# A change to a kernel

A Trainium2 kernel in Tile. Each change is traced through the code before it is run; then its result is given, and at the end why.

## The inputs

From the reference program:

~~~python
D_MODEL = 2048
BATCH = 1
SEQ = 256
DEPTH = 2
N_MIXERS = 2
N_RET_LAYERS = (DEPTH + 1) // 2
N_MLA_LAYERS = DEPTH // 2
EPS = 1e-6
ROPE_BASE = 10000.0
BLOCK = 128
RET_HEADS = 8
RET_DK = D_MODEL // RET_HEADS
RET_DV = 2 * RET_DK
RET_WIDTH = RET_HEADS * RET_DV
RET_QK = RET_HEADS * RET_DK
RET_IN = 2 * RET_QK + 2 * RET_WIDTH
MLA_HEADS = 16
MLA_NOPE = 128
MLA_ROPE = 64
MLA_V = 128
MLA_Q_RANK = 512
MLA_KV_RANK = 512
MLA_WIDTH = MLA_HEADS * MLA_V
MLA_IN = MLA_Q_RANK + MLA_KV_RANK + MLA_ROPE + MLA_WIDTH
DEPTH_2 = 1
HEAD_DIM = 64
A_HEADS = 8
A_WIDTH = A_HEADS * HEAD_DIM
CHUNK = 128
B_WIDTH = 768
CONV_WIDTH = 3
DILATION_PATTERNS = ((128, 1), (512, 4), (2048, 16))
C_HEADS_PER_PATTERN = 4
C_HEADS = C_HEADS_PER_PATTERN * len(DILATION_PATTERNS)
C_WIDTH = C_HEADS * HEAD_DIM
D_MIX = A_WIDTH + B_WIDTH + C_WIDTH
PROJ_SIZES = (A_WIDTH, A_WIDTH, B_WIDTH, B_WIDTH, B_WIDTH, C_WIDTH, C_WIDTH, C_WIDTH)
D_IN_PROJ = sum(PROJ_SIZES)
D_FF = 4 * D_MODEL
def setup_inputs(seed=0):
    out = dict(first_inputs(seed))
    for name, value in second_inputs(seed + 1).items():
        if name != "x":
            out[name + "_2"] = value
    return out
def setup_inputs(seed=0):
    import zlib
    import numpy as np
    out = dict(_drawn_inputs(seed))
    spreads = {}
    factors = {'ada_b': 4.454,
     'ret_gn_g': 4.329,
     'mla_q_norm_g': 8.0,
     'mla_kv_norm_g': 8.0,
     'attn_norm_2': 2.737,
     'q_norm_2': 41.705,
     'k_norm_2': 38.638,
     'mlp_norm_2': 11.439,
     'sgu_b_2': 4.865}
    for name, (base, spread) in spreads.items():
        noise = np.random.default_rng([zlib.crc32(name.encode()), seed]).standard_normal(out[name].shape)
        drawn = base * np.exp(spread * noise) if base else spread * noise
        out[name] = jnp.asarray(drawn.astype(out[name].dtype))
    for name, factor in factors.items():
        out[name] = (out[name] * factor).astype(out[name].dtype)
    return out
~~~

## The kernel

This version passes the check below. Parts that the changes do not touch are left out, as marked.

~~~python
import math
from collections import deque
from contextlib import ExitStack
import numpy as np
import concourse.bass as bass
import concourse.tile as tile
from concourse import mybir
from concourse._compat import with_exitstack
F32 = mybir.dt.float32
BF16 = mybir.dt.bfloat16
F32R = mybir.dt.float32r
I32 = mybir.dt.int32
AF = mybir.ActivationFunctionType
# ... lines 14 to 20 stand in the diff
MT = 2
KT = D // P
EPS = 1e-6
NEG = -1e30
RH, RDK, RDV = 8, 256, 512
MH, NOPE, ROPE, MV = 16, 128, 64, 128
MLA_SCALE = (NOPE + ROPE) ** -0.5
CH, HD = 12, 64
DFF = 4 * D
TWO_PI = 2.0 * math.pi
MAGIC = 12582912.0
def _pi_parts():
    parts, rest = [], TWO_PI
    for _ in range(3):
        m, e = math.frexp(rest)
        p = math.floor(m * 256.0) / 256.0 * 2.0**e
        parts.append(p)
        rest -= p
    parts.append(float(np.float32(rest)))
    return parts
@with_exitstack
def tile_model(ctx: ExitStack, tc: tile.TileContext, A: dict, out: bass.AP):
    nc = tc.nc
    V, SC, G, PE, SY = nc.vector, nc.scalar, nc.gpsimd, nc.tensor, nc.sync
    const = ctx.enter_context(tc.tile_pool(name="const", bufs=1))
    raws = ctx.enter_context(tc.tile_pool(name="raws", bufs=6))
    wspl = ctx.enter_context(tc.tile_pool(name="wspl", bufs=3))
# ... lines 48 to 54 stand in the diff
        return psA.tile([P, MT, 512], F32, name=name, tag="acc")
    def tp_tile(name):
        return psT.tile([P, 512], F32, name=name, tag="tp")
    def mm_tile(name):
        return psT.tile([P, 512], F32, name=name, tag="mm")
# ... lines 60 to 143 stand in the diff
        return f"{s}_{uid[0]}"
    last_pe = [None]
    def in_order(ins):
        if last_pe[0] is not None:
            tc.add_manual_dep(ins.ins, last_pe[0].name,
                              mybir.DependencyInfo(mybir.DependencyClass.NoSync, mybir.DependencyReason.DATA),
                              reason="in_order")
        last_pe[0] = ins.ins
        return ins
    bg = deque()
    def bg_step(n=1):
        for _ in range(n):
            if bg:
                bg.popleft()()
    def split(dst, src, scale=None, n=None):
        hi, lo = dst[:, 0], dst[:, 1]
        if scale is None:
            SC.activation(hi, src, AF.Copy)
            V.tensor_tensor(out=lo, in0=src, in1=hi.bitcast(F32), op=ALU.subtract)
        else:
            SC.activation(hi, src, AF.Copy, scale=scale)
            V.scalar_tensor_tensor(out=lo, in0=src, scalar=scale, in1=hi.bitcast(F32),
                                   op0=ALU.mult, op1=ALU.subtract)
# ... lines 167 to 170 left out
        f(PE.matmul(o, ah, bh, start=start, stop=False))
        f(PE.matmul(o, ah, bl, start=False, stop=False))
        f(PE.matmul(o, al, bh, start=False, stop=stop))
    def gemm(acc, lhs, pieces, kts, ncols, first, last, bgn=0, kstep=2):
        i, nk = 0, len(kts)
        while i < nk:
# ... lines 177 to 179 left out
            raw = raws.tile([P, kstep, ncols], F32, name=nm("raw"), tag="raw")
            c0 = 0
            for w, lo_c, hi_c in pieces:
                SY.dma_start(
                    raw[:, :g, c0:c0 + hi_c - lo_c],
                    w[kts[i] * P:(kts[i] + g) * P, lo_c:hi_c].rearrange("(k p) n -> p k n", p=P))
                c0 += hi_c - lo_c
            ws = wspl.tile([P, 2, kstep, ncols], F32R, name=nm("ws"), tag="ws")
            split(ws[:, :, :g], raw[:, :g])
            for j in range(g):
                t, q = lhs(kts[i + j])
                for mt in range(MT):
                    m = slice(mt * P, (mt + 1) * P)
                    mm3(acc[:, mt, :ncols], (t[:, 0, q, m], t[:, 1, q, m]), (ws[:, 0, j], ws[:, 1, j]),
                        first and i + j == 0, last and i + j == nk - 1, order=False)
            i += g
            if bgn:
                bg_step(bgn)
    def lhs_of(tiles):
        return lambda kt: (tiles[kt // 4], kt % 4)
# ... lines 200 to 254 stand in the diff
        V.tensor_reduce(out=t, in_=stt, axis=AX.X, op=ALU.add)
        r = small.tile([P, MT], F32, name=nm(name), tag=name, bufs=1)
        rstd_of(r, t, 1.0 / D)
        return r
    def transposeT(src, nblk, name):
        views = []
        for b0 in range(0, nblk, 2):
            ps = tp_tile(nm(name))
            n = min(2, nblk - b0)
            for b in range(n):
                for mt in range(MT):
                    in_order(PE.transpose(ps[:, b * S + mt * P:b * S + (mt + 1) * P], src(b0 + b, mt), ident))
# ... lines 267 to 288 stand in the diff
        for b0, nb, ps in transposeT(lambda b, mt: xs[n][:, mt, b * P:(b + 1) * P], 4, "tp_u"):
            for b in range(nb):
                q = b0 + b
                split(t[:, :, q], ps[:, b * S:(b + 1) * S], scale=col[:, n * 4 + q:n * 4 + q + 1])
        return t
# ... lines 294 to 297 left out
    w_in = A["ret_w_in"][0]
    QK = RH * RDK
    def ret_pieces(h, which):
        if which == "qk":
            return [(w_in, h * RDK, (h + 1) * RDK), (w_in, QK + h * RDK, QK + (h + 1) * RDK)]
# ... lines 303 to 321 stand in the diff
            acc = acc_tile(nm("accp"))
            gemm(acc, lhs_of(hT), ret_pieces(*cw), kts, 512, True, True, bgn=per)
            if gi == 0:
                if ci % 2 == 0:
                    pt = heap.tile([P, 2, MT, 512], F32, name=nm("part"), tag="T")
                part_tiles[cw] = pt[:, ci % 2]
                SC.activation(part_tiles[cw], acc, AF.Copy)
            else:
                V.tensor_tensor(out=part_tiles[cw], in0=acc, in1=part_tiles[cw], op=ALU.add)
            if not emitted and not bg:
                emitted = True
                mod_hT(0, x, r0, nxt, hT)
        if not emitted:
# ... lines 335 to 345 stand in the diff
        ro = work.tile([P, MT, 512], F32, name=nm("rope"), tag="rope")
        for mt in range(MT):
            t = work.tile([P, 512], F32, name=nm("rt"), tag="tmp")
            t4 = t.rearrange("p (a b f) -> p a b f", a=2, b=2)
            o4 = ro[:, mt].rearrange("p (a f) -> p a f", f=P)
            V.tensor_tensor(out=o4, in0=src[:, mt].rearrange("p (a f) -> p a f", f=P),
                            in1=cosT[:, mt].unsqueeze(1).to_broadcast([P, 4, P]), op=ALU.mult)
            V.tensor_tensor(out=t.rearrange("p (a f) -> p a f", f=P), in0=src[:, mt].rearrange("p (a f) -> p a f", f=P),
                            in1=sinT[:, mt].unsqueeze(1).to_broadcast([P, 4, P]), op=ALU.mult)
            r4 = ro[:, mt].rearrange("p (a b f) -> p a b f", a=2, b=2)
            for b in range(2):
                V.tensor_tensor(out=r4[:, :, b], in0=r4[:, :, b], in1=t4[:, :, 1 - b],
                                op=ALU.add if b else ALU.subtract)
        qk = work.tile([P, 2, 4, S], F32R, name=nm("qkT"), tag="qkT")
        for b0, n, ps in transposeT(lambda b, mt: ro[:, mt, b * P:(b + 1) * P], 4, "tp_qk"):
            split(qk[:, :, b0:b0 + 2].rearrange("p h b s -> p h (b s)"), ps)
# ... lines 362 to 368 stand in the diff
        for j in range(2):
            a = lambda m: (qk[:, 0, 2 + j, m * P:(m + 1) * P], qk[:, 1, 2 + j, m * P:(m + 1) * P])
            mm3(ps[:, 0:256], a(0), (qk[:, 0, j], qk[:, 1, j]), j == 0, j == 1)
        for j in range(2):
            a = lambda m: (qk[:, 0, 2 + j, m * P:(m + 1) * P], qk[:, 1, 2 + j, m * P:(m + 1) * P])
            mm3(ps[:, 256:384], a(1), (qk[:, 0, j, P:S], qk[:, 1, j, P:S]), j == 0, j == 1)
        sf = work.tile([P, 384], F32, name=nm("sf"), tag="sf", bufs=2)
        V.tensor_tensor(out=sf[:, 0:S], in0=ps[:, 0:S], in1=dec, op=ALU.mult)
        V.tensor_tensor(out=sf[:, S:384], in0=ps[:, S:384], in1=dec[:, 0:P], op=ALU.mult)
        ss = work.tile([P, 2, 384], F32R, name=nm("ss"), tag="ss", bufs=2)
        split(ss, sf)
        return ss
    def ret_v(h, src):
        v = work.tile([P, 2, MT, 512], F32R, name=nm("v"), tag="v")
        split(v, src)
# ... lines 384 to 407 left out
        for b0, nb, ps in transposeT(lambda b, mt: y[:, mt, b * P:(b + 1) * P], 4, "tp_y"):
# ... lines 409 to 412 left out
    def proj(pieces, tiles, ncols=512, bgn=0, kts=None):
        acc = acc_tile(nm("acc"))
        gemm(acc, lhs_of(tiles), pieces, kts or list(range(KT)), ncols, True, True, bgn=bgn)
        return acc
    bgc = [0]
    def ret_head_part(h):
        dec = load_decay(h)
# ... lines 420 to 424 left out
    def ret_stage(h, stage, bgn=1):
# ... lines 426 to 435 left out
    def out_chunk(w, tiles, n, kts, bgn=0, g=None):
        acc = proj([(w, n * 512, (n + 1) * 512)], tiles, bgn=bgn, kts=kts)
# ... lines 438 to 445 left out
    for h in range(NPH):
        ret_head_part(h)
        if h < 3:
            which = ("qk", "v", "g")[h]
            acc = proj(ret_pieces(NPH, which), hT, bgn=1)
            if h % 2 == 0:
                pt4 = heap.tile([P, 2, MT, 512], F32, name=nm("part"), tag="T")
            part_tiles[NPH, which] = pt4[:, h % 2]
            SC.activation(part_tiles[NPH, which], acc, AF.Copy)
    ret_head_part(NPH)
    for n in range(4):
        out_chunk(w_o, yT, n, list(range(0, 16)), bgn=1, g=gate[0, n])
# ... lines 458 to 460 left out
    st1_ = stat_tile("st1")
    for n in range(4):
        out_chunk(w_o, yT, n, list(range(16, 32)), bgn=1, g=gate[0, n])
        add_stat(st1_, n, x[n])
    while bg:
        bg_step()
    r1 = finish_rstd(st1_, "r1")
# ... lines 468 to 475 stand in the diff
    cmask = work.tile([P, S], F32, name="cmask", tag="D", bufs=3)
    G.dma_start(cmask, A["k_mask"][3])
    def latent(c0, gcol):
# ... lines 479 to 485 stand in the diff
        cn = work.tile([P, MT, 512], F32, name=nm("cn"), tag="y")
        for mt in range(MT):
            SC.activation(cn[:, mt], acc[:, mt], AF.Copy, scale=rs[:, mt:mt + 1])
        t = heap_T(nm("cT"))
        for b0, nb, ps in transposeT(lambda b, mt: cn[:, mt, b * P:(b + 1) * P], 4, "tp_c"):
            for b in range(nb):
                q = b0 + b
                split(t[:, :, q], ps[:, b * S:(b + 1) * S], scale=gcol[:, q:q + 1])
        return {0: t}
# ... lines 495 to 501 stand in the diff
        for b in range(2):
            V.tensor_tensor(out=d4[:, :, b], in0=s4[:, :, b],
                            in1=cos32[mt].unsqueeze(1).to_broadcast([P, nh, 32]), op=ALU.mult)
            V.tensor_tensor(out=t[:, :, b], in0=s4[:, :, 1 - b],
# ... lines 506 to 525 stand in the diff
    def probs_T(pr):
        ps = tp_tile(nm("tp_p"))
        for i in range(3):
            in_order(PE.transpose(ps[:, i * P:(i + 1) * P], pr[:, i * P:(i + 1) * P], ident))
        ss = work.tile([P, 2, 384], F32R, name=nm("pT"), tag="ss", bufs=2)
        split(ss, ps[:, :384])
        return ss
    def attn_v(o, n, ss, v0, v1):
        if n == 0:
            mm3(o, (ss[:, 0, 0:P], ss[:, 1, 0:P]), v0, True, True)
        else:
            mm3(o, (ss[:, 0, P:S], ss[:, 1, P:S]), v0, True, False)
# ... lines 538 to 544 stand in the diff
        for mt in range(MT):
            a3 = acc[:, mt, 0:384].rearrange("p (h d) -> p h d", h=2)
            SC.activation(qs[:, mt, 0:256].rearrange("p (h d) -> p h d", h=2), a3[:, :, 0:NOPE], AF.Copy)
            rope_small(qs[:, mt, 256:384].rearrange("p (h d) -> p h d", h=2), a3[:, :, NOPE:192], mt, 2)
        qT = work.tile([P, 2, 3, S], F32R, name=nm("qT"), tag="qkT")
        for b0, nb, ps in transposeT(lambda b, mt: qs[:, mt, b * P:(b + 1) * P], 3, "tp_q"):
            split(qT[:, :, b0:b0 + nb].rearrange("p h b s -> p h (b s)"), ps[:, :nb * S])
        acc = acc_tile(nm("acckv"))
        gemm(acc, lhs_of(ckvT), [(w_ukv, p * 512, (p + 1) * 512)], list(range(4)), 512, True, True, bgn=1)
        a4 = acc.rearrange("p m (h e d) -> p m h e d", h=2, e=2)
        ks = work.tile([P, MT, 2, P], F32, name=nm("ks"), tag="tmp")
        kv = work.tile([P, 2, 4, S], F32R, name=nm("kv"), tag="v")
        for mt in range(MT):
            SC.activation(ks[:, mt], a4[:, mt, :, 0], AF.Copy)
            split(kv[:, :, 2 + mt].rearrange("p s (h d) -> p s h d", h=2), a4[:, mt, :, 1])
        for b0, nb, ps in transposeT(lambda b, mt: ks[:, mt, b], 2, "tp_k"):
            split(kv[:, :, 0:2].rearrange("p h b s -> p h (b s)"), ps)
        rden = small.tile([P, 4], F32, name=nm("rden"), tag="rden", bufs=2)
# ... lines 563 to 565 left out
        for hh in range(2):
            rb = slice(hh * ROPE, (hh + 1) * ROPE)
            ps = mm_tile(nm("ps_sc"))
            for n, (a, b) in enumerate(SEG):
                w = b - a
                t = slice(n * P, (n + 1) * P)
                mm3(ps[:, a:b], (qT[:, 0, hh, t], qT[:, 1, hh, t]), (kv[:, 0, hh, :w], kv[:, 1, hh, :w]), True, False)
                mm3(ps[:, a:b], (qT[rb, 0, 2, t], qT[rb, 1, 2, t]), (krT[rb, 0, :w], krT[rb, 1, :w]), False, True)
            pr = work.tile([P, 384], F32, name=nm("pr"), tag="sf", bufs=2)
            ix = [2 * hh, 2 * hh + 1]
            softmax_rows(ps, cmask, SEG, MLA_SCALE, pr, mx[:, 2 * hh:2 * hh + 2],
                         [mx[:, i:i + 1] for i in ix], [den[:, i:i + 1] for i in ix])
            prs.append(pr)
        sss = [probs_T(pr) for pr in prs]
        o_ps = mm_tile(nm("ps_o"))
        for hh in range(2):
            vh = lambda m: (kv[:, 0, 2 + m, hh * P:(hh + 1) * P], kv[:, 1, 2 + m, hh * P:(hh + 1) * P])
            for n in range(MT):
                attn_v(o_ps[:, (n * 2 + hh) * P:(n * 2 + hh + 1) * P], n, sss[hh], vh(0), vh(1))
        V.reciprocal(rden, den)
# ... lines 586 to 594 stand in the diff
        t = yT[p // 2]
        ps = transposeT(lambda b, mt: og[:, mt, b], 2, "tp_o")[0][2]
# ... lines 597 to 612 stand in the diff
    sf2 = stat_tile("sf2")
    fgb = []
    uT = {}
    for n in range(4):
        out_chunk(A["mla_w_out"][0], yT, n, list(range(KT)), g=gate[1, n])
        fg = work.tile([P, 512], F32, name=nm("fgb"), tag="bc", bufs=4)
        G.dma_start(fg, A["final_norm_g"][n * 512:(n + 1) * 512].partition_broadcast(P))
        fgb.append(fg)
        add_stat(st2_, n, x[n])
        t = work.tile([P, MT, 512], F32, name=nm("xf"), tag="y")
        V.tensor_tensor(out=t, in0=x[n], in1=fg.unsqueeze(1).to_broadcast([P, MT, 512]), op=ALU.mult)
        add_stat(sf2, n, t)
        uT[n] = scaled_T(x, n, fag)
    r1 = finish_rstd(st2_, "r1b")
    tot = small.tile([P, MT], F32, name="totf", tag="tot", bufs=2)
    V.tensor_reduce(out=tot, in_=sf2, axis=AX.X, op=ALU.add)
    V.tensor_tensor(out=tot, in0=tot, in1=r1, op=ALU.mult)
    V.tensor_tensor(out=tot, in0=tot, in1=r1, op=ALU.mult)
# ... lines 631 to 633 left out
    V.tensor_tensor(out=rr, in0=r1, in1=r2, op=ALU.mult)
    def rows_scaled(dst, acc, ncols, func=AF.Copy, r=rr):
        for mt in range(MT):
            SC.activation(dst[:, mt], acc[:, mt, :ncols], func, scale=r[:, mt:mt + 1])
    w_in = A["w_in_2"][0]
    O_U, O_V, O_B, O_C, O_X, O_Q, O_K, O_VC = 0, 512, 1024, 1792, 2560, 3328, 4096, 4864
    masks = []
    for i in range(3):
        m_ = work.tile([P, S], F32, name=f"mask{i}", tag="D", bufs=3)
# ... lines 643 to 647 left out
    co = heap.tile([P, MT, CH, HD], F32, name="co", tag="T")
    def head_normT(acc, gcol, tag):
        qs = work.tile([P, MT, 384], F32, name=nm("qs2"), tag="rope")
        rows_scaled(qs, acc, 384)
        sq = work.tile([P, MT, 384], F32, name=nm("sq2"), tag="y")
        V.tensor_tensor(out=sq, in0=qs, in1=qs, op=ALU.mult)
        sm = small.tile([P, 12], F32, name=nm("sm"), tag="sm")
        V.tensor_reduce(out=sm, in_=sq.rearrange("p m (h d) -> p (m h) d", d=HD), axis=AX.X, op=ALU.add)
        rs = small.tile([P, 12], F32, name=nm("rs2"), tag="rs2")
        rstd_of(rs, sm, 1.0 / HD)
        q3 = qs.rearrange("p m (h d) -> p (m h) d", d=HD)
        V.tensor_tensor(out=q3, in0=q3, in1=rs.unsqueeze(2).to_broadcast([P, 12, HD]), op=ALU.mult)
        qT = work.tile([P, 2, 3, S], F32R, name=nm("qT2"), tag=tag)
        for b0, nb, ps in transposeT(lambda b, mt: qs[:, mt, b * P:(b + 1) * P], 3, "tp_q2"):
            split(qT[:, :, b0:b0 + nb].rearrange("p h b s -> p h (b s)"), ps[:, :nb * S], scale=gcol)
# ... lines 663 to 670 stand in the diff
            split(vv[:, :, mt], acc[:, mt, :384], scale=rr[:, mt:mt + 1])
        for b in range(3):
            prs = []
            for i in range(2):
                h = half * 6 + 2 * b + i
                rb = slice(i * HD, i * HD + HD)
                ps = mm_tile(nm("ps_s2"))
                for n, (a, e) in enumerate(SEG):
                    w = e - a
                    t = slice(n * P, (n + 1) * P)
                    mm3(ps[:, a:e], (qT[rb, 0, b, t], qT[rb, 1, b, t]), (kT[rb, 0, b, :w], kT[rb, 1, b, :w]), True, True)
                pr = work.tile([P, 384], F32, name=nm("pr2"), tag="sf", bufs=2)
                softmax_rows(ps, masks[h // 4], SEG, CSC, pr, cm[:, :, h], [cm[:, n, h:h + 1] for n in range(2)],
                             [cden[:, n, h:h + 1] for n in range(2)])
                prs.append(pr)
# ... lines 686 to 693 left out
            h0 = half * 6 + 2 * b
            SC.activation(co[:, :, h0:h0 + 2], o4, AF.Copy)
    mM = small.tile([P, MT, 4], F32, name="mM", tag="mM", bufs=1)
    V.tensor_tensor(out=mM, in0=cm[:, :, 0:4], in1=cm[:, :, 4:8], op=ALU.max)
    V.tensor_tensor(out=mM, in0=mM, in1=cm[:, :, 8:12], op=ALU.max)
    ce = small.tile([P, MT, CH], F32, name="ce", tag="ce", bufs=1)
    for p_ in range(3):
        V.tensor_tensor(out=ce[:, :, 4 * p_:4 * p_ + 4], in0=cm[:, :, 4 * p_:4 * p_ + 4], in1=mM, op=ALU.subtract)
    SC.activation(ce, ce, AF.Exp, scale=CSC)
    ct = small.tile([P, MT, CH], F32, name="ct", tag="ct", bufs=1)
    V.tensor_tensor(out=ct, in0=ce, in1=cden, op=ALU.mult)
    V.tensor_tensor(out=mM, in0=ct[:, :, 0:4], in1=ct[:, :, 4:8], op=ALU.add)
    V.tensor_tensor(out=mM, in0=mM, in1=ct[:, :, 8:12], op=ALU.add)
    V.reciprocal(mM, mM)
    for p_ in range(3):
        V.tensor_tensor(out=ce[:, :, 4 * p_:4 * p_ + 4], in0=ce[:, :, 4 * p_:4 * p_ + 4], in1=mM, op=ALU.mult)
    co3 = co.rearrange("p m h d -> p (m h) d")
    V.tensor_tensor(out=co3, in0=co3,
                    in1=ce.rearrange("p m h -> p (m h)").unsqueeze(2).to_broadcast([P, MT * CH, HD]), op=ALU.mult)
    yT = {}
    cof = co.rearrange("p m h d -> p m (h d)")
    KC = 10
    for b0, nb, ps in transposeT(lambda b, mt: cof[:, mt, b * P:(b + 1) * P], 6, "tp_yc"):
        for b in range(nb):
            kt = KC + b0 + b
            if kt // 4 not in yT:
                yT[kt // 4] = heap_T(nm("yT2"))
        kt = KC + b0
# ... lines 722 to 729 left out
        ps = tp_tile(nm("tp_sg"))
        for i in range(4):
            PE.transpose(ps[:, i * P:(i + 1) * P], sg[:, h4 * 4 + i], ident)
        V.tensor_tensor(out=sgf[:, h4 * 4:h4 * 4 + 4], in0=ps.rearrange("p (h i) -> p h i", h=4),
                        in1=tri.unsqueeze(1).to_broadcast([P, 4, P]), op=ALU.mult)
    split(sgT, sgf)
    acc = proj([(w_in, O_V, O_V + 512)], uT)
    av = work.tile([P, 2, MT, 512], F32R, name="av", tag="v")
    for mt in range(MT):
        split(av[:, :, mt], acc[:, mt], scale=rr[:, mt:mt + 1])
    acc = proj([(w_in, O_U, O_U + 512)], uT)
    au = work.tile([P, MT, 512], F32, name="au", tag="g", bufs=GB)
    rows_scaled(au, acc, 512)
    ya = work.tile([P, MT, 512], F32, name="ya", tag="y")
    for h4 in range(2):
        ps = mm_tile(nm("ps_sg"))
        for i in range(4):
            h = h4 * 4 + i
            o = ps[:, i * P:(i + 1) * P].rearrange("p (c d) -> p c d", c=2)
            mm3(o, (sgT[:, 0, h], sgT[:, 1, h]),
                (av[:, 0, :, h * HD:(h + 1) * HD], av[:, 1, :, h * HD:(h + 1) * HD]), True, True)
# ... lines 751 to 757 stand in the diff
        split(yT[0][:, :, b0:b0 + 2].rearrange("p h b s -> p h (b s)"), ps)
    yT[1] = heap_T("yTb")
    for half in range(2):
        c0 = half * 384
        cs_ = work.tile([P, MT, 384], F32, name=nm("cs"), tag="g", bufs=GB)
        rows_scaled(cs_, proj([(w_in, O_C + c0, O_C + c0 + 384)], uT, ncols=384), 384)
        acc = proj([(w_in, O_X + c0, O_X + c0 + 384)], uT, ncols=384)
        z = work.tile([P, MT, 384], F32, name=nm("z"), tag="rope")
        for mt in range(MT):
            V.scalar_tensor_tensor(out=z[:, mt], in0=acc[:, mt, :384], scalar=rr[:, mt:mt + 1], in1=cs_[:, mt],
                                   op0=ALU.mult, op1=ALU.mult)
        zT = work.tile([P, 3, S + 2], F32, name=nm("zT"), tag="v")
        V.memset(zT[:, :, 0:2], 0.0)
        for b0, nb, ps in transposeT(lambda b, mt: z[:, mt, b * P:(b + 1) * P], 3, "tp_z"):
# ... lines 772 to 778 stand in the diff
                                       op0=ALU.mult, op1=ALU.add)
        bs_ = work.tile([P, MT, 384], F32, name=nm("bsc"), tag="y")
        rows_scaled(bs_, proj([(w_in, O_B + c0, O_B + c0 + 384)], uT, ncols=384), 384)
        for b0, nb, ps in transposeT(lambda b, mt: bs_[:, mt, b * P:(b + 1) * P], 3, "tp_b"):
            V.tensor_tensor(out=cv[:, b0:b0 + nb], in0=ps[:, :nb * S].rearrange("p (b s) -> p b s", s=S),
                            in1=cv[:, b0:b0 + nb], op=ALU.mult)
        for b in range(3):
            kt = 4 + half * 3 + b
            split(yT[kt // 4][:, :, kt % 4], cv[:, b])
    for n in range(4):
        for mt in range(MT):
            V.scalar_tensor_tensor(out=x[n][:, mt], in0=x[n][:, mt], scalar=r1[:, mt:mt + 1], in1=fgb[n],
                                   op0=ALU.mult, op1=ALU.mult)
# ... lines 792 to 830 left out
def _constants():
# ... lines 832 to 834 left out
    freq = np.power(f(10000.0), -np.arange(0, 256, 2, dtype=f) / f(256)).astype(f)
# ... lines 836 to 842 left out
        same = (a - b) % (dil or 1) == 0
# ... lines 844 to 867 left out
~~~

## The check

Each version is built for the chip and then run in the instruction-level simulator with its race detector on. The run must end, and the outputs must be finite and agree with the reference within bounds. A version can fail by a data race, a semaphore race, a deadlock, NaN or inf, wrong values, a read of memory that it has not written, or a refusal by the build. The simulator fills memory that was never written with NaN and refuses most reads of bytes that still belong to an earlier tile. Tile gives a tile its slot at its first write; tiles of one tag take their slots in the order in which the code first writes them, while other ready work may be reordered; a deadlock over slots is found when the kernel is built.

## Change 1, to the kernel above

~~~diff
--- before.py
+++ after.py
@@ -14,7 +14,8 @@
 ALU = mybir.AluOpType
 AX = mybir.AxisListType
 GB = 2
-MLA_ORDER = ["g0", "p0", "g1", "p1", "p2", "g2", "p3", "p4", "g3", "p5", "p6", "p7"]
+GROUPS = [2, 2, 3, 4, 5]
+MLA_ORDER = ["g0", "p0", "g1", "p1", "p2", "g2", "p3", "p4", "g3", "p5", "g4", "p6", "p7"]
 P = 128
 D = 2048
 S = 256
@@ -48,7 +49,7 @@
     heap = ctx.enter_context(tc.tile_pool(name="heap", bufs=10))
     xpool = ctx.enter_context(tc.tile_pool(name="xpool", bufs=4))
     work = ctx.enter_context(tc.tile_pool(name="work", bufs=1))
-    small = ctx.enter_context(tc.tile_pool(name="small", bufs=2))
+    small = ctx.enter_context(tc.tile_pool(name="small", bufs=1))
     psA = ctx.enter_context(tc.tile_pool(name="psA", bufs=2, space=bass.MemoryType.PSUM))
     psT = ctx.enter_context(tc.tile_pool(name="psT", bufs=2, space=bass.MemoryType.PSUM))
     def acc_tile(name):
@@ -60,84 +61,38 @@
     def heap_T(name):
         return heap.tile([P, 2, 4, S], F32R, name=name, tag="T")
     ident = const.tile([P, P], F32, name="ident")
-    G.dma_start(ident, A["k_ident"])
-    ct_ = work.tile([16, P], F32, name="ct_", tag="sf", bufs=2)
-    SY.dma_start(ct_, A["c"].rearrange("o (r p) -> (o r) p", p=P))
-    st1 = work.tile([P, P], F32, name="st1", tag="v")
-    V.memset(st1[0:32], 0.0)
-    G.dma_start(st1[16:48], A["norm_g"].rearrange("l (r p) -> (l r) p", p=P))
-    G.dma_start(st1[48:80], A["ret_gn_g"].rearrange("l (r p) -> (l r) p", p=P))
-    G.dma_start(st1[80:96], A["final_norm_g"].rearrange("(r p) -> r p", p=P))
-    G.dma_start(st1[96:112], A["attn_norm_2"].rearrange("l (r p) -> (l r) p", p=P))
-    G.dma_start(st1[112:128], A["mlp_norm_2"].rearrange("l (r p) -> (l r) p", p=P))
-    st2 = work.tile([P, P], F32, name="st2", tag="D", bufs=3)
-    for l in range(2):
-        G.dma_start(st2[32 * l:32 * l + 32],
-                    A["ada_b"][l, 0:2 * D].rearrange("(r p) -> r p", p=P))
-    G.dma_start(st2[64:72], A["sgu_b_2"][0])
-    G.dma_start(st2[72:90], A["conv_w_2"][0].rearrange("i (r p) -> (i r) p", p=P))
-    for i in range(2):
-        G.dma_start(st2[90:91, HD * i:HD * i + HD], A["q_norm_2"])
-        G.dma_start(st2[91:92, HD * i:HD * i + HD], A["k_norm_2"])
-    G.dma_start(st2[92:96], A["mla_q_norm_g"][0].rearrange("(r p) -> r p", p=P))
-    G.dma_start(st2[96:100], A["mla_kv_norm_g"][0].rearrange("(r p) -> r p", p=P))
-    freq = work.tile([P, P], F32, name="freq", tag="qkT")
-    G.dma_start(freq, A["k_freq"].partition_broadcast(P))
-    posi = const.tile([P, MT], I32, name="posi")
-    for mt in range(MT):
-        G.dma_start(posi[:, mt:mt + 1],
-                    A["positions"][:, mt * P:(mt + 1) * P].rearrange("o p -> p o"))
+    cst = work.tile([16, P], F32, name="cst", tag="sf", bufs=2)
+    SY.dma_start(cst, A["c"].rearrange("o (r p) -> (o r) p", p=P))
+    SC.dma_start(ident, A["k_ident"])
     x = [xpool.tile([P, MT, 512], F32, name=f"x{n}", tag="x") for n in range(4)]
     for n in range(4):
         SY.dma_start(x[n], A["x"][0, :, n * 512:(n + 1) * 512].rearrange("(m p) d -> p m d", p=P))
+    st1 = work.tile([P, P], F32, name="st1", tag="v")
+    SC.dma_start(st1[0:32], A["norm_g"].rearrange("l (r p) -> (l r) p", p=P))
+    for l in range(2):
+        SC.dma_start(st1[32 + 32 * l:64 + 32 * l], A["ada_b"][l, 0:2 * D].rearrange("(r p) -> r p", p=P))
     ones = const.tile([P, P], F32, name="ones")
     V.memset(ones, 1.0)
     mhalf = const.tile([P, 32], F32, name="mhalf")
     V.memset(mhalf, -0.5)
     cact = const.tile([P, KT], F32, name="cact")
     tp = tp_tile("tp_c0")
-    PE.transpose(tp[:, 0:16], ct_, ident[0:16, 0:16])
+    PE.transpose(tp[:, 0:16], cst, ident[0:16, 0:16])
     SC.activation(cact, tp[:, 0:16], AF.Silu)
-    cols1 = const.tile([P, P], F32, name="cols1")
-    cols2 = const.tile([P, 100], F32, name="cols2")
+    cols1 = const.tile([P, 96], F32, name="cols1")
     tp = tp_tile("tp_cols")
-    PE.transpose(tp[:, 0:P], st1, ident)
-    V.tensor_copy(cols1, tp[:, 0:P])
-    tp = tp_tile("tp_cols2")
-    PE.transpose(tp[:, 0:100], st2[0:100], ident[0:100, 0:100])
-    V.tensor_copy(cols2, tp[:, 0:100])
-    ngc = [cols1[:, 16:32], cols1[:, 32:48]]
-    gnc = cols1[:, 48:80]
-    mgc = cols1[:, 112:128]
-    shb = [cols2[:, 0:16], cols2[:, 32:48]]
-    scb = [cols2[:, 16:32], cols2[:, 48:64]]
-    fag = const.tile([P, KT], F32, name="fag")
-    V.tensor_tensor(out=fag, in0=cols1[:, 80:96], in1=cols1[:, 96:112], op=ALU.mult)
+    PE.transpose(tp[:, 0:96], st1[0:96], ident[0:96, 0:96])
+    SC.activation(cols1, tp[:, 0:96], AF.Copy)
+    ngc = [cols1[:, 0:16], cols1[:, 16:32]]
+    shb = [cols1[:, 32:48], cols1[:, 64:80]]
+    scb = [cols1[:, 48:64], cols1[:, 80:96]]
     def rstd_of(dst, total, scale):
         n = dst.shape[-1] if len(dst.shape) == 2 else None
-        t = small.tile(list(total.shape), F32, name="rs_t", tag="rs_t", bufs=3)
+        t = small.tile(list(total.shape), F32, name="rs_t", tag="rs_t", bufs=2)
         V.tensor_scalar(out=t, in0=total, scalar1=scale, scalar2=EPS, op0=ALU.mult, op1=ALU.add)
         m = mhalf[:, 0:n] if n is not None else mhalf[:, 0:total.shape[1] * total.shape[2]].rearrange(
             "p (a b) -> p a b", a=total.shape[1])
         G.tensor_tensor(out=dst, in0=t, in1=m, op=ALU.pow)
-    cosT = const.tile([P, MT, P], F32, name="cosT")
-    sinT = const.tile([P, MT, P], F32, name="sinT")
-    posf = const.tile([P, MT], F32, name="posf")
-    V.tensor_copy(posf, posi)
-    ang = work.tile([P, MT, P], F32, name="ang", tag="g", bufs=GB)
-    rn = work.tile([P, MT, P], F32, name="rn", tag="rope")
-    for mt in range(MT):
-        V.tensor_scalar(out=ang[:, mt], in0=freq, scalar1=posf[:, mt:mt + 1], scalar2=None, op0=ALU.mult)
-    V.tensor_scalar(out=rn, in0=ang, scalar1=1.0 / TWO_PI, scalar2=MAGIC, op0=ALU.mult, op1=ALU.add)
-    V.tensor_scalar(out=rn, in0=rn, scalar1=MAGIC, scalar2=None, op0=ALU.subtract)
-    for p_ in _pi_parts():
-        V.scalar_tensor_tensor(out=ang, in0=rn, scalar=-p_, in1=ang, op0=ALU.mult, op1=ALU.add)
-    V.tensor_scalar(out=ang, in0=ang, scalar1=3.1415925, scalar2=-3.1415925, op0=ALU.min, op1=ALU.max)
-    SC.activation(sinT, ang, AF.Sin)
-    V.tensor_scalar(out=rn, in0=ang, scalar1=-1.0, scalar2=None, op0=ALU.mult)
-    V.tensor_tensor(out=rn, in0=rn, in1=ang, op=ALU.max)
-    V.tensor_scalar(out=rn, in0=rn, scalar1=-1.0, scalar2=math.pi / 2, op0=ALU.mult, op1=ALU.add)
-    SC.activation(cosT, rn, AF.Sin)
     uid = [0]
     def nm(s):
         uid[0] += 1
@@ -200,55 +155,60 @@
     Acol = [const.tile([P, KT], F32, name=f"Acol{l}") for l in range(2)]
     Bcol = [const.tile([P, KT], F32, name=f"Bcol{l}") for l in range(2)]
     gate = {}
-    def ada_items(l, part, c0, ncols):
-        kk = 1024 // ncols
+    def ada_items(src, shape, reduce):
+        size = math.prod(shape)
+        kk = max(1, 1024 // size)
         st = {}
+        def view(ap):
+            return ap.rearrange("p (a b) -> p a b", a=shape[0]) if len(shape) == 2 else ap
         def load(i):
             def f():
                 if i == 0:
-                    st["acc"] = work.tile([P, 512], F32, name=nm("aacc"), tag="aacc")
-                acc = st["acc"][:, :ncols]
-                raw = raws.tile([P, kk, ncols], F32, name=nm("araw"), tag="raw")
-                base = part * D + c0
-                SY.dma_start(raw, A["ada_w"][l, i * kk * P:(i + 1) * kk * P, base:base + ncols].rearrange(
-                    "(k p) n -> p k n", p=P))
+                    st["acc"] = work.tile([P, 1024], F32, name=nm("aacc"), tag="aacc")[:, :size]
+                raw = raws.tile([P, kk, size], F32, name=nm("araw"), tag="raw")
+                for j in range(kk):
+                    SY.dma_start(view(raw[:, j]), src(slice((i * kk + j) * P, (i * kk + j + 1) * P)))
                 for j in range(kk):
                     kt = i * kk + j
                     if kt == 0:
-                        V.tensor_scalar(out=acc, in0=raw[:, j], scalar1=cact[:, 0:1], scalar2=None, op0=ALU.mult)
+                        V.tensor_scalar(out=st["acc"], in0=raw[:, j], scalar1=cact[:, 0:1], scalar2=None,
+                                        op0=ALU.mult)
                     else:
-                        V.scalar_tensor_tensor(out=acc, in0=raw[:, j], scalar=cact[:, kt:kt + 1], in1=acc,
-                                               op0=ALU.mult, op1=ALU.add)
+                        V.scalar_tensor_tensor(out=st["acc"], in0=raw[:, j], scalar=cact[:, kt:kt + 1],
+                                               in1=st["acc"], op0=ALU.mult, op1=ALU.add)
             return f
-        def reduce_cols():
+        return [load(i) for i in range(KT // kk)] + [lambda: reduce(st["acc"])]
+    def mod_items(l, c0, ncols):
+        w = A["ada_w"][l][:, 0:2 * D].rearrange("k (s c) -> k s c", s=2)
+        n = ncols // P
+        def reduce(acc):
             ps = tp_tile(nm("tp_ada"))
-            n = ncols // P
-            for q in range(n):
-                PE.matmul(ps[:, q:q + 1], st["acc"][:, q * P:(q + 1) * P], ones[:, 0:1], start=True, stop=True)
-            k0 = c0 // P
-            ks = slice(k0, k0 + n)
-            if part == 0:
-                V.tensor_tensor(out=Bcol[l][:, ks], in0=ps[:, :n], in1=shb[l][:, ks], op=ALU.add)
-            else:
-                t = small.tile([P, 4], F32, name=nm("sct"), tag="sct")
-                V.tensor_tensor(out=t[:, :n], in0=ps[:, :n], in1=scb[l][:, ks], op=ALU.add)
-                V.scalar_tensor_tensor(out=Acol[l][:, ks], in0=t[:, :n], scalar=1.0, in1=ngc[l][:, ks],
-                                       op0=ALU.add, op1=ALU.mult)
-        def reduce_gate():
-            t = work.tile([P, 512], F32, name=nm("gate"), tag="bc", bufs=4)
-            G.dma_start(t, A["ada_b"][l, 2 * D + c0:2 * D + c0 + 512].partition_broadcast(P))
-            ps = tp_tile(nm("tp_gate"))
-            PE.matmul(ps, ones, st["acc"], start=True, stop=True)
-            V.tensor_tensor(out=t, in0=ps, in1=t, op=ALU.add)
-            gate[l, c0 // 512] = t
-        items = [load(i) for i in range(KT // kk)]
-        items.append(reduce_gate if part == 2 else reduce_cols)
-        return items
+            for q in range(2 * n):
+                PE.matmul(ps[:, q:q + 1], acc[:, q * P:(q + 1) * P], ones[:, 0:1], start=True, stop=True)
+            ks = slice(c0 // P, c0 // P + n)
+            t = small.tile([P, 4], F32, name=nm("sct"), tag="sct")
+            V.tensor_tensor(out=t[:, :n], in0=ps[:, n:2 * n], in1=scb[l][:, ks], op=ALU.add)
+            V.scalar_tensor_tensor(out=Acol[l][:, ks], in0=t[:, :n], scalar=1.0, in1=ngc[l][:, ks],
+                                   op0=ALU.add, op1=ALU.mult)
+            V.tensor_tensor(out=Bcol[l][:, ks], in0=ps[:, :n], in1=shb[l][:, ks], op=ALU.add)
+        return ada_items(lambda r: w[r, :, c0:c0 + ncols], (2, ncols), reduce)
+    def gate_items(l, c0, ncols):
+        w = A["ada_w"][l]
+        def reduce(acc):
+            for q in range(ncols // 512):
+                b = 2 * D + c0 + q * 512
+                t = work.tile([P, 512], F32, name=nm("gate"), tag="bc", bufs=4)
+                SY.dma_start(t, A["ada_b"][l, b:b + 512].partition_broadcast(P))
+                ps = tp_tile(nm("tp_gate"))
+                PE.matmul(ps, ones, acc[:, q * 512:(q + 1) * 512], start=True, stop=True)
+                V.tensor_tensor(out=t, in0=ps, in1=t, op=ALU.add)
+                gate[l, c0 // 512 + q] = t
+        return ada_items(lambda r: w[r, 2 * D + c0:2 * D + c0 + ncols], (ncols,), reduce)
     def stat_tile(name):
         return small.tile([P, MT, 4], F32, name=nm(name), tag="stat", bufs=2)
     def add_stat(stt, n, src):
         for mt in range(MT):
-            j = work.tile([P, 512], BF16, name=nm("junk"), tag="ht")
+            j = work.tile([P, 512], BF16, name=nm("junk"), tag="tmp")
             SC.activation(j, src[:, mt], AF.Square, accum_out=stt[:, mt, n:n + 1])
     def finish_rstd(stt, name):
         t = small.tile([P, MT], F32, name=nm("tot"), tag="tot", bufs=2)
@@ -267,22 +227,28 @@
             views.append((b0, n, ps))
         return views
     def mod_hT(l, xs, r, kts, tiles):
-        for k0 in range(kts[0], kts[-1] + 1, 2):
-            n = k0 // 4
-            if n not in tiles:
-                tiles[n] = heap_T(nm("hT"))
-            cs = (k0 % 4) * P
-            xn = work.tile([P, MT, S], F32, name=nm("xn"), tag="tmp")
-            for mt in range(MT):
-                V.tensor_scalar(out=xn[:, mt], in0=xs[n][:, mt, cs:cs + S], scalar1=r[:, mt:mt + 1],
-                                scalar2=None, op0=ALU.mult)
-            ps = transposeT(lambda b, mt: xn[:, mt, b * P:(b + 1) * P], 2, "tp_h")[0][2]
-            for b in range(2):
-                kt = k0 + b
-                q = kt % 4
-                src = ps[:, b * S:(b + 1) * S]
-                t = work.tile([P, S], F32, name=nm("ht"), tag="ht")
-                SC.activation(t, src, AF.Identity, scale=Acol[l][:, kt:kt + 1], bias=Bcol[l][:, kt:kt + 1])
+        xn = {}
+        for k0 in range(0, len(kts), 2):
+            pair = kts[k0:k0 + 2]
+            ps = tp_tile(nm("tp_h"))
+            for b, kt in enumerate(pair):
+                n, q = kt // 4, kt % 4
+                if n not in xn:
+                    cs = slice(q * P, min(4, q + len(kts) - k0 - b) * P)
+                    xn[n] = work.tile([P, MT, 512], F32, name=nm("xn"), tag="rope" if n % 2 else "y")
+                    for mt in range(MT):
+                        V.tensor_scalar(out=xn[n][:, mt, cs], in0=xs[n][:, mt, cs], scalar1=r[:, mt:mt + 1],
+                                        scalar2=None, op0=ALU.mult)
+                for mt in range(MT):
+                    in_order(PE.transpose(ps[:, b * S + mt * P:b * S + (mt + 1) * P],
+                                          xn[n][:, mt, q * P:(q + 1) * P], ident))
+            for b, kt in enumerate(pair):
+                n, q = kt // 4, kt % 4
+                if n not in tiles:
+                    tiles[n] = heap_T(nm("hT"))
+                t = work.tile([P, 384], F32, name=nm("ht"), tag="sf", bufs=2)[:, :S]
+                SC.activation(t, ps[:, b * S:(b + 1) * S], AF.Identity,
+                              scale=Acol[l][:, kt:kt + 1], bias=Bcol[l][:, kt:kt + 1])
                 split(tiles[n][:, :, q], t)
     def scaled_T(xs, n, col):
         t = heap_T(nm("uT"))
@@ -303,19 +269,28 @@
         b = 2 * QK + (RH * RDV if which == "g" else 0)
         return [(w_in, b + h * RDV, b + (h + 1) * RDV)]
     hT = {}
-    groups = [[0, 1], [2, 3], [4, 5, 6, 7], [8, 9, 10, 11], [12, 13, 14, 15]]
+    groups, k0 = [], 0
+    for n in GROUPS:
+        groups.append(list(range(k0, k0 + n)))
+        k0 += n
     NPH = 4
     part_chunks = [(h, w) for h in range(NPH) for w in ("qk", "v", "g")]
     part_tiles = {}
-    for item in ada_items(0, 1, 0, 256) + ada_items(0, 0, 0, 256):
+    def group_items(kts):
+        items, c0, n = [], kts[0] * P, len(kts) * P
+        while n:
+            m = n if n <= 512 else 256
+            items += mod_items(0, c0, m)
+            c0, n = c0 + m, n - m
+        return items
+    for item in group_items(groups[0]):
         item()
     mod_hT(0, x, r0, groups[0], hT)
     for gi, kts in enumerate(groups):
         nxt = groups[gi + 1] if gi + 1 < len(groups) else None
         if nxt:
-            nco = len(nxt) * P
-            bg.extend(ada_items(0, 1, nxt[0] * P, nco) + ada_items(0, 0, nxt[0] * P, nco))
-        steps = len(part_chunks) * len(kts) // 2
+            bg.extend(group_items(nxt))
+        steps = len(part_chunks) * -(-len(kts) // 2)
         per = -(-len(bg) * 4 // (steps * 3)) if nxt else 0
         emitted = nxt is None
         for ci, cw in enumerate(part_chunks):
@@ -335,11 +310,53 @@
             while bg:
                 bg_step()
             mod_hT(0, x, r0, nxt, hT)
+    st2 = work.tile([P, P], F32, name="st2", tag="v")
+    SC.dma_start(st2[0:32], A["ret_gn_g"].rearrange("l (r p) -> (l r) p", p=P))
+    SC.dma_start(st2[32:48], A["final_norm_g"].rearrange("(r p) -> r p", p=P))
+    SC.dma_start(st2[48:64], A["attn_norm_2"].rearrange("l (r p) -> (l r) p", p=P))
+    SC.dma_start(st2[64:80], A["mlp_norm_2"].rearrange("l (r p) -> (l r) p", p=P))
+    SC.dma_start(st2[80:88], A["sgu_b_2"][0])
+    SC.dma_start(st2[88:106], A["conv_w_2"][0].rearrange("i (r p) -> (i r) p", p=P))
+    for i in range(2):
+        SC.dma_start(st2[106:107, HD * i:HD * i + HD], A["q_norm_2"])
+        SC.dma_start(st2[107:108, HD * i:HD * i + HD], A["k_norm_2"])
+    SC.dma_start(st2[108:112], A["mla_q_norm_g"][0].rearrange("(r p) -> r p", p=P))
+    SC.dma_start(st2[112:116], A["mla_kv_norm_g"][0].rearrange("(r p) -> r p", p=P))
+    cols2 = const.tile([P, 116], F32, name="cols2")
+    tp = tp_tile("tp_cols2")
+    in_order(PE.transpose(tp[:, 0:116], st2[0:116], ident[0:116, 0:116]))
+    SC.activation(cols2, tp[:, 0:116], AF.Copy)
+    gnc, mgc = cols2[:, 0:32], cols2[:, 64:80]
+    fag = const.tile([P, KT], F32, name="fag")
+    V.tensor_tensor(out=fag, in0=cols2[:, 32:48], in1=cols2[:, 48:64], op=ALU.mult)
+    freq = work.tile([P, P], F32, name="freq", tag="qkT")
+    SC.dma_start(freq, A["k_freq"].partition_broadcast(P))
+    posi = const.tile([P, MT], I32, name="posi")
+    for mt in range(MT):
+        SC.dma_start(posi[:, mt:mt + 1],
+                     A["positions"][:, mt * P:(mt + 1) * P].rearrange("o p -> p o"))
+    cosT = const.tile([P, MT, P], F32, name="cosT")
+    sinT = const.tile([P, MT, P], F32, name="sinT")
+    posf = const.tile([P, MT], F32, name="posf")
+    V.tensor_copy(posf, posi)
+    ang = work.tile([P, MT, P], F32, name="ang", tag="g", bufs=GB)
+    rn = work.tile([P, MT, P], F32, name="rn", tag="rope")
+    for mt in range(MT):
+        V.tensor_scalar(out=ang[:, mt], in0=freq, scalar1=posf[:, mt:mt + 1], scalar2=None, op0=ALU.mult)
+    V.tensor_scalar(out=rn, in0=ang, scalar1=1.0 / TWO_PI, scalar2=MAGIC, op0=ALU.mult, op1=ALU.add)
+    V.tensor_scalar(out=rn, in0=rn, scalar1=MAGIC, scalar2=None, op0=ALU.subtract)
+    for p_ in _pi_parts():
+        V.scalar_tensor_tensor(out=ang, in0=rn, scalar=-p_, in1=ang, op0=ALU.mult, op1=ALU.add)
+    V.tensor_scalar(out=ang, in0=ang, scalar1=3.1415925, scalar2=-3.1415925, op0=ALU.min, op1=ALU.max)
+    SC.activation(sinT, ang, AF.Sin)
+    V.tensor_scalar(out=rn, in0=ang, scalar1=-1.0, scalar2=None, op0=ALU.mult)
+    V.tensor_tensor(out=rn, in0=rn, in1=ang, op=ALU.max)
+    V.tensor_scalar(out=rn, in0=rn, scalar1=-1.0, scalar2=math.pi / 2, op0=ALU.mult, op1=ALU.add)
+    SC.activation(cosT, rn, AF.Sin)
+    for c0 in range(0, D, 1024):
+        bg.extend(gate_items(0, c0, 1024))
     for c0 in range(0, D, 512):
-        bg.extend(ada_items(0, 2, c0, 512))
-    for c0 in range(0, D, 512):
-        bg.extend(ada_items(1, 1, c0, 512))
-        bg.extend(ada_items(1, 0, c0, 512))
+        bg.extend(mod_items(1, c0, 512))
     yT = {}
     st_h = {}
     def rope_qk(h, src):
@@ -362,7 +379,7 @@
         return qk
     def load_decay(h):
         dec = work.tile([P, S], F32, name=nm("dec"), tag="D", bufs=3)
-        G.dma_start(dec, A["k_decay"][h])
+        SY.dma_start(dec, A["k_decay"][h])
         return dec
     def ret_scores(h, qk, dec):
         ps = mm_tile(nm("ps_s"))
@@ -468,8 +485,8 @@
     hT = {}
     for n in range(4):
         mod_hT(1, x, r1, list(range(4 * n, 4 * n + 4)), hT)
-    for c0 in range(0, D, 512):
-        bg.extend(ada_items(1, 2, c0, 512))
+    for c0 in range(0, D, 1024):
+        bg.extend(gate_items(1, c0, 1024))
     w_in = A["mla_w_in"][0]
     w_uq = A["mla_w_uq"][0]
     w_ukv = A["mla_w_ukv"][0]
@@ -479,7 +496,7 @@
         acc = proj([(w_in, c0, c0 + 512)], hT, bgn=1)
         stt = small.tile([P, MT], F32, name=nm("lst"), tag="lst")
         for mt in range(MT):
-            j = work.tile([P, 512], BF16, name=nm("junk"), tag="ht")
+            j = work.tile([P, 512], BF16, name=nm("junk"), tag="tmp")
             SC.activation(j, acc[:, mt], AF.Square, accum_out=stt[:, mt:mt + 1])
         rs = small.tile([P, MT], F32, name=nm("lrs"), tag="lrs")
         rstd_of(rs, stt, 1.0 / 512)
@@ -495,7 +512,7 @@
     cos32 = [cosT[:, mt].rearrange("p (j q) -> p j q", q=4)[:, :, 0] for mt in range(MT)]
     sin32 = [sinT[:, mt].rearrange("p (j q) -> p j q", q=4)[:, :, 0] for mt in range(MT)]
     def rope_small(dst, src, mt, nh):
-        t = work.tile([P, 2, 2, 32], F32, name=nm("rs_"), tag="ht")
+        t = work.tile([P, 2, 2, 32], F32, name=nm("rs_"), tag="sf", bufs=2)
         t = t[:, :nh]
         s4 = src.rearrange("p a (b f) -> p a b f", b=2)
         d4 = dst.rearrange("p a (b f) -> p a b f", b=2)
@@ -506,20 +523,13 @@
                             in1=sin32[mt].unsqueeze(1).to_broadcast([P, nh, 32]), op=ALU.mult)
         for b in range(2):
             V.tensor_tensor(out=d4[:, :, b], in0=d4[:, :, b], in1=t[:, :, b], op=ALU.add if b else ALU.subtract)
-    cqT = latent(0, cols2[:, 92:96])
-    ckvT = latent(512, cols2[:, 96:100])
-    acc = proj([(w_in, 1024, 1088)], hT, ncols=64, bgn=1)
-    kr = work.tile([P, MT, P], F32, name="kr", tag="tmp")
-    for mt in range(MT):
-        rope_small(kr[:, mt, 0:ROPE].unsqueeze(1), acc[:, mt, 0:ROPE].unsqueeze(1), mt, 1)
-        V.tensor_copy(kr[:, mt, ROPE:P], kr[:, mt, 0:ROPE])
-    krT = heap.tile([P, 2, S], F32R, name="krT", tag="T")
-    split(krT, transposeT(lambda b, mt: kr[:, mt], 1, "tp_kr")[0][2][:, :S])
+    cqT = latent(0, cols2[:, 108:112])
+    ckvT = latent(512, cols2[:, 112:116])
     def softmax_rows(ps, mask, segs, scale, pr, m_all, m_out, den_out):
         for i, (a, b) in enumerate(segs):
             V.tensor_tensor_reduce(out=pr[:, a:b], in0=ps[:, a:b], in1=mask[:, S - (b - a):S], scale=1.0, scalar=-3.0e38,
                                    op0=ALU.add, op1=ALU.max, accum_out=m_out[i])
-        nb = small.tile([P, 2], F32, name=nm("nb"), tag="nb", bufs=4)
+        nb = small.tile([P, 2], F32, name=nm("nb"), tag="nb", bufs=2)
         V.tensor_scalar(out=nb, in0=m_all, scalar1=-scale, scalar2=None, op0=ALU.mult)
         for i, (a, b) in enumerate(segs):
             SC.activation(pr[:, a:b], pr[:, a:b], AF.Exp, scale=scale, bias=nb[:, i:i + 1], accum_out=den_out[i])
@@ -538,7 +548,7 @@
             mm3(o, (ss[:, 0, S:384], ss[:, 1, S:384]), v1, False, True)
     SEG = [(0, P), (P, 384)]
     yT = {}
-    def mla_pair(p, g):
+    def mla_pair(p):
         acc = acc_tile(nm("accq"))
         gemm(acc, lhs_of(cqT), [(w_uq, p * 384, (p + 1) * 384)], list(range(4)), 384, True, True, bgn=1)
         qs = work.tile([P, MT, 384], F32, name=nm("qs"), tag="rope")
@@ -586,9 +596,8 @@
         og = work.tile([P, MT, 2, P], F32, name=nm("og"), tag="y")
         for n in range(MT):
             for hh in range(2):
-                c = ((2 * p + hh) % 4) * P
                 V.scalar_tensor_tensor(out=og[:, n, hh], in0=o_ps[:, (n * 2 + hh) * P:(n * 2 + hh + 1) * P],
-                                       scalar=rden[:, 2 * hh + n:2 * hh + n + 1], in1=g[:, n, c:c + P],
+                                       scalar=rden[:, 2 * hh + n:2 * hh + n + 1], in1=gs[2 * p + hh][:, n],
                                        op0=ALU.mult, op1=ALU.mult)
         if p % 2 == 0:
             yT[p // 2] = heap_T(nm("yT1"))
@@ -597,16 +606,29 @@
         q0 = 2 * (p % 2)
         split(t[:, :, q0:q0 + 2].rearrange("p h b s -> p h (b s)"), ps)
     gs = {}
-    def g_chunk(gch):
-        acc = proj([(w_in, 1088 + gch * 512, 1088 + (gch + 1) * 512)], hT, bgn=1)
+    krT = heap.tile([P, 2, S], F32R, name="krT", tag="T")
+    G_HEADS = [3, 4, 3, 3, 3]
+    def g_chunk(i):
+        h0, n = sum(G_HEADS[:i]), G_HEADS[i] * MV
+        k = ROPE if i == 0 else 0
+        c0 = 1088 + h0 * MV - k
+        acc = proj([(w_in, c0, c0 + k + n)], hT, ncols=k + n, bgn=1)
         g = work.tile([P, MT, 512], F32, name=nm("mg"), tag="g", bufs=GB)
-        SC.activation(g, acc, AF.Silu)
-        gs[gch] = g
+        if k:
+            kr = work.tile([P, MT, P], F32, name="kr", tag="tmp")
+            for mt in range(MT):
+                rope_small(kr[:, mt, 0:ROPE].unsqueeze(1), acc[:, mt, 0:ROPE].unsqueeze(1), mt, 1)
+                V.tensor_copy(kr[:, mt, ROPE:P], kr[:, mt, 0:ROPE])
+        SC.activation(g[:, :, :n], acc[:, :, k:k + n], AF.Silu)
+        if k:
+            split(krT, transposeT(lambda b, mt: kr[:, mt], 1, "tp_kr")[0][2][:, :S])
+        for h in range(G_HEADS[i]):
+            gs[h0 + h] = g[:, :, h * MV:(h + 1) * MV]
     for step in MLA_ORDER:
         if step[0] == "g":
             g_chunk(int(step[1]))
         else:
-            mla_pair(int(step[1]), gs[int(step[1]) // 2])
+            mla_pair(int(step[1]))
     while bg:
         bg_step()
     st2_ = stat_tile("st2")
@@ -663,8 +685,8 @@
         return qT
     for half in range(2):
         c0 = half * 384
-        qT = head_normT(proj([(w_in, O_Q + c0, O_Q + c0 + 384)], uT, ncols=384), cols2[:, 90:91], "qkT")
-        kT = head_normT(proj([(w_in, O_K + c0, O_K + c0 + 384)], uT, ncols=384), cols2[:, 91:92], "v")
+        qT = head_normT(proj([(w_in, O_Q + c0, O_Q + c0 + 384)], uT, ncols=384), cols2[:, 106:107], "qkT")
+        kT = head_normT(proj([(w_in, O_K + c0, O_K + c0 + 384)], uT, ncols=384), cols2[:, 107:108], "v")
         acc = proj([(w_in, O_VC + c0, O_VC + c0 + 384)], uT, ncols=384)
         vv = heap.tile([P, 2, MT, 384], F32R, name=nm("vv"), tag="T")
         for mt in range(MT):
@@ -751,7 +773,7 @@
         for i in range(4):
             h = h4 * 4 + i
             o = ps[:, i * P:(i + 1) * P].rearrange("p (c d) -> p c d", c=2)
-            V.scalar_tensor_tensor(out=ya[:, :, h * HD:(h + 1) * HD], in0=o, scalar=cols2[:, 64 + h:65 + h],
+            V.scalar_tensor_tensor(out=ya[:, :, h * HD:(h + 1) * HD], in0=o, scalar=cols2[:, 80 + h:81 + h],
                                    in1=au[:, :, h * HD:(h + 1) * HD], op0=ALU.add, op1=ALU.mult)
     yT[0] = heap_T("yTa")
     for b0, nb, ps in transposeT(lambda b, mt: ya[:, mt, b * P:(b + 1) * P], 4, "tp_ya"):
@@ -772,7 +794,7 @@
             SC.activation(zT[:, b0:b0 + nb, 2:S + 2], ps[:, :nb * S].rearrange("p (b s) -> p b s", s=S), AF.Copy)
         cv = work.tile([P, 3, S], F32, name=nm("cv"), tag="qkT")
         for b in range(3):
-            w_ = lambda i: cols2[:, 72 + 6 * i + 3 * half + b:73 + 6 * i + 3 * half + b]
+            w_ = lambda i: cols2[:, 88 + 6 * i + 3 * half + b:89 + 6 * i + 3 * half + b]
             V.tensor_scalar(out=cv[:, b], in0=zT[:, b, 0:S], scalar1=w_(0), scalar2=None, op0=ALU.mult)
             for i in (1, 2):
                 V.scalar_tensor_tensor(out=cv[:, b], in0=zT[:, b, i:S + i], scalar=w_(i), in1=cv[:, b],
~~~

### Trace

1. The diff, in order.
- `GROUPS` is new; `MLA_ORDER` gains "g4".
- Pool `small` goes from 2 buffers to 1; `rs_t` 3 to 2, `nb` 4 to 2.
- Prologue: `st1` keeps 96 rows; many loads move from G to SC; `cols1` is [P, 96]; rope tables move later.
- `ada_items` is rebuilt; `aacc` grows to [P, 1024]; `mod_items` and `gate_items` are new.
- `junk` moves from "ht" to "tmp".
- `mod_hT` takes odd lists, with `xn` in "rope"/"y" and `t` in "sf".
- `st2`, `cols2` and the rope tables now follow the groups.
- `load_decay` and the gate bias load on SY.
- `kr`, `krT` and the gates merge into five `g_chunk` calls over `G_HEADS`; `mla_pair` reads `gs` per head.
- The `cols2` indices shift.

2. First constants. `st1[0:32]` takes norm_g (2x16 rows); `st1[32 + 32 * l:64 + 32 * l]` takes rows 32:64 and 64:96. The transpose reads `st1[0:96]`, all written. Per layer, 2D of `ada_b` gives 16 shift rows then 16 scale rows: shb at 32 and 64, scb at 48 and 80, as named. The removed memset covered rows that nothing reads now. Closed.

3. Second constants. Rows of `st2`: 0:32, 32:48, 48:64, 64:80, 80:88 (8 of sgu_b), 88:106 (3*768/128 = 18), 106, 107, 108:112, 112:116. Both halves of 106 and 107 are written by `HD * i`. Transpose `st2[0:116]` is covered. Readers use 80+h, 88+6i+3half+b (maximum 88+12+3+2 = 105), 106, 107, 108:112 and 112:116. `gnc`, `mgc` and `fag` are first used after this block on the printed lines. `cosT` is read by `rope_qk`, later still. Closed.

4. May SC and SY carry these DMAs? The Trainium skill's DMA page restricts casts and accumulates to GpSimd, with plain copies allowed from SP and ACT. The destinations are F32, or I32 for `posi`. The norm and bias inputs have a reference dtype matching the F32 weights that SY already loads; `_constants` is partly left out, so the dtype of `k_decay` is unseen. No cast appears in the printed lines.

5. `ada_items`. For `mod_items(0, 0, 256)`: size 512, kk = 2, raw [P, 2, 512], 8 loads, KT covered. For ncols 384: size 768, kk = 1, 16 loads. For 512: size 1024, kk = 1. Raw is at most 4096 bytes, equal to gemm's 2*512*4. The view puts shift in columns 0:n*P and scale after, so `ps[:, :n]` is shift and `ps[:, n:2 * n]` scale; Bcol and Acol take them accordingly. `sct` holds 4 and n is at most 4. Each matmul is a single start/stop into its own column, and nothing accumulates over a cleared bit. Correct.

6. Group items. Lengths 2, 2, 3, 4, 5 give columns at 0, 256, 512, 896, 1408. The last is 640: m = 256, then 384, ending at 2048. No column is missed or repeated.

7. `mod_hT` by hand. [0, 1]: cs = 0:256. [4, 5, 6]: n = 1, cs = 0:384; the second pair is [6] alone and fills only `ps[:, 0:S]`, which is all that is read. [7..10]: kt 7 has q = 3, cs = 384:512; kt 8 has k0 = 0, b = 1, so 4-0-1 = 3, cs = 0:384; then 9 and 10 lie inside. [11..15]: kt 11 gives 384:512; kt 12 gives min(4, 5-0-1) = 4; 15 stands alone. Does any transpose read an unscaled column? None does. Two n values of one call never share a tag, as parity alternates. Closed.

8. Odd gemm. With nk = 3, i = 0 takes 2, i = 2 takes g = 1; `raw[:, :g]`, `ws[:, :, :g]` and `range(g)` follow g. The line setting g is left out; the slices show that it is variable. Stop falls on i + j == nk - 1 = 2. hT[1] block 3 arrives a group later and is read only then.

9. Heap slots. Groups: hT 4 + six part tiles = 10 of 10, first written in an order that never needs an eleventh. MLA: hT 4, cqT, ckvT, krT = 7; yT[0] at p0, yT[1] at p2, yT[2] at p4 make 10. yT[3] at p6 needs one freed: "g4", the last reader of hT, precedes "p6". Held.

10. Gate slots, tag "g", two buffers. Heads: g0 0-2, g1 3-6, g2 7-9, g3 10-12, g4 13-15. g2 needs g0 free: head 2's last use is p1, earlier. g3 needs g1: head 6 is in p3, earlier. g4 needs g2: heads 8, 9 in p4, earlier. p6 reads 12 and 13, p7 14 and 15, both live. Columns: g0 from 1024 width 448, g1 1472, g2 1984, g4 2752 to 3136 = MLA_IN. Each head maps to its own columns. `krT` is written in g0, before p0 reads it.

11. Shared tags. "sf": `rope_small` temporaries end before the pair's `pr` tiles, and those end at `probs_T` before the next pair. "tmp": `junk`, `kr`, `ks` follow one another. "v": `st1` ends before `st2`. "bc": layer 1 gates are issued after layer 0's last `out_chunk`. `aacc` with one buffer: each reduce precedes the next load. `sct`, `lst`, `lrs`, `sm`, `rs2` are used one after another, so one buffer cannot hold itself. The small tags in the left-out retention lines cannot be checked.

12. Gates by key. c0 = 0 writes 0 and 1, c0 = 1024 writes 2 and 3. Layer 0 needs 34 background items where 36 stood first, so the keys come no later by count; layer 1 is drained by `while bg`.

13. Space in bytes, visible tags. raws 24576, wspl 24576, heap 81920, xpool 16384: 147456. Work: D 3072, sf 3072, v 8192, qkT 8192, g 8192, rope 4096, tmp 2048, y 4096, bc 8192, ss 6144, aacc 4096: 59392. Const about 4448. Sum 211296 against about 212992 (208 KiB on the skill's SBUF page), leaving about 1.7 KB for `small`. Its visible tags, rounded to 32 bytes, take about 0.9 KB, with some left out. aacc adds 2048, "ht" gives back 1024, cols1 and cols2 net -64, and the cut buffers return several hundred. It appears to fit, tightly; left-out tags prevent a full total.

14. Weighing. No certain fault was met. The riskiest new access is the per-head gate read across two rotating "g" slots; `MLA_ORDER` closes it, since each replaced chunk's last pair precedes its replacement. The tight SBUF total is the remaining doubt, with the unseen small tags behind it. The forecast is a pass.

Verdict before the run: it passes the check (chance of passing: 77 in 100).

### Result

The version passed the check.

## Why change 1 passed

A near version deadlocked:

~~~text
DeadlockException: Deadlock detected!
Tile mask2_10159 (needed by I-10160, InstDMACopy from kernel.py::665) is waiting for a slot of tag 'D' of pool 'work' (bufs=3); all of that tag's slots are held by cmask_6639, mask0_10155, mask1_10157.
Tile fgb_1603_9592 (needed by I-9593, InstDMACopy from kernel.py::641) is waiting for a slot of tag 'bc' of pool 'work' (bufs=4); all of that tag's slots are held by gate_1185_7045, gate_1187_7050, gate_1273_7555, gate_1275_7560.
Tile rs__1212_7198 (needed by I-7200, InstTensorTensor from kernel.py::522) is waiting for a slot of tag 'tmp' of pool 'work' (bufs=1); all of that tag's slots are held by kr_7197.
[cut]
~~~

From that version to this one:

~~~diff
--- before.py
+++ after.py
@@ -513,5 +513,5 @@
     sin32 = [sinT[:, mt].rearrange("p (j q) -> p j q", q=4)[:, :, 0] for mt in range(MT)]
     def rope_small(dst, src, mt, nh):
-        t = work.tile([P, 2, 2, 32], F32, name=nm("rs_"), tag="tmp")
+        t = work.tile([P, 2, 2, 32], F32, name=nm("rs_"), tag="sf", bufs=2)
         t = t[:, :nh]
         s4 = src.rearrange("p a (b f) -> p a b f", b=2)
~~~

The tightest new place is `rope_small`, called while `kr` is being filled. In `g_chunk(0)`, `kr` has `tag="tmp"`, a tag with one slot. The first write in `rope_small` goes to `d4`, a view of `kr`, so `kr` takes that slot. The next write goes to the temporary `t`. `kr` stays live until the `tp_kr` transpose, which comes after both `rope_small` calls of that chunk, so `t` must not need the same tag. The line that keeps this right is `name=nm("rs_"), tag="sf", bufs=2`. No `pr` tile of pair 0 is written before these temporaries end, and the `pr` tiles of an earlier pair end at its `probs_T`.

The near version differs only there, with `tag="tmp"`. Its message names the pair: `rs__1212_7198`, needed by I-7200 (InstTensorTensor), waits for `tmp` (bufs=1), held by `kr_7197`. The add that consumes `t`, and so the release of `kr`, can never come. The waits of `mask2` and `fgb` are likely work stuck behind it. In the passing kernel before the change, `tag="ht"` kept `t` apart from `kr`. The rule, one slot per buffer of a tag, comes from the message and the kernel's tags. The build found the cycle, so no program of the near version reaches a chip.

The trace in hindsight. Two sentences are false, though neither hides a fault. Step 2 says that the removed memset covered rows that nothing reads now: it covered `st1[0:32]`, which the transpose still reads and `ngc` uses; the memset can go because the `norm_g` load now writes all of those rows. Step 12 says that the keys come no later by count: that holds for the four together (34 items against 36), but `gate[0, 0]` now comes with item 17 instead of 9 and `gate[0, 2]` with item 34 instead of 27. Step 11 carries the case in part: it closes "sf" by saying the `rope_small` temporaries end before the `pr` tiles, and lists `kr` under "tmp". It never notes that `kr` is live while `rope_small` runs, which is why a different tag is needed; step 1 lists the move of `junk` but omits the move of `rs_` from "ht" to "sf". The riskiest place named in step 14, the gate slots, holds on recount: g2, g3 and g4 follow p1, p3 and p4. Step 4 assumes input dtypes that the lines do not print, step 8 rests on the left-out line setting `g`, and step 13 on left-out `small` tags. The pass settles the fit in SBUF and those doubts for the build and the simulator only.

To carry over. When a helper's temporary moves to another pool tag, check at every call site whether the destination it fills already holds that tag's only slot and stays live past the temporary's first write.
